# A change to a kernel

A Trainium2 kernel in raw Bass. Each change is traced through the code before it is run; then its result is given, and at the end why.

## The inputs

From the reference program:

~~~python
D_MODEL = 2048
BATCH = 1
SEQ = 256
DEPTH = 1
DEC_BATCH = 8
DEC_SEQ = 4
PAST_LEN = 2048
PAGE_SIZE = 128
BRANCH_W = D_MODEL // 2
N_BRANCH = 5
S5_GROUP = 16
S5_GROUPS = BRANCH_W // S5_GROUP
S5_STATE = 64
HG_HEADS = 8
HG_DK = BRANCH_W // HG_HEADS
HG_DV = BRANCH_W // HG_HEADS
GLA_HEADS = 4
GLA_KEY_W = BRANCH_W // 2
GLA_DK = GLA_KEY_W // GLA_HEADS
GLA_DV = BRANCH_W // GLA_HEADS
GLA_RANK = 16
GLA_GATE_TEMP = 16.0
LRU_BLOCKS = 8
LRU_BW = BRANCH_W // LRU_BLOCKS
CONV_W = 4
LRU_C = 8.0
N_MEM = 256
MEM_HEADS = 4
MEM_HD = BRANCH_W // MEM_HEADS
CHUNK = 64
EPS = 1e-6
IN_SPLITS = (
    ("a_x", BRANCH_W), ("a_g", BRANCH_W),
    ("b_q", BRANCH_W), ("b_f", BRANCH_W), ("b_i", BRANCH_W), ("b_g", BRANCH_W),
    ("c_q", GLA_KEY_W), ("c_k", GLA_KEY_W), ("c_v", BRANCH_W), ("c_r", GLA_RANK), ("c_g", BRANCH_W),
    ("d_x", BRANCH_W), ("d_g", BRANCH_W),
    ("e_q", BRANCH_W), ("e_g", BRANCH_W),
)
IN_WIDTH = sum(w for _, w in IN_SPLITS)
~~~

The reference program's inputs, by name, type and shape:

~~~text
x_prompt: float32 [1, 256, 2048]
x_sample: float32 [8, 4, 2048]
mem_prompt: float32 [1, 256, 2048]
state_s5_re: float32 [1, 8, 64, 64]
state_s5_im: float32 [1, 8, 64, 64]
state_hgrn: float32 [1, 8, 8, 128, 128]
state_gla: float32 [1, 8, 4, 128, 256]
state_rglru: float32 [1, 8, 1024]
state_conv: float32 [1, 8, 3, 1024]
cache_mem_k: float32 [1, 8, 256, 4, 256]
cache_mem_v: float32 [1, 8, 256, 4, 256]
norm_pre: float32 [1, 2048]
norm_post: float32 [1, 2048]
w_in: float32 [1, 2048, 13328]
s5_lam_re: float32 [1, 64, 64]
s5_lam_im: float32 [1, 64, 64]
s5_log_dt: float32 [1, 64]
s5_b_re: float32 [1, 64, 64, 16]
s5_b_im: float32 [1, 64, 64, 16]
s5_c_re: float32 [1, 64, 16, 64]
s5_c_im: float32 [1, 64, 16, 64]
s5_d: float32 [1, 1024]
s5_w_glu: float32 [1, 1024, 1024]
hg_lb_logits: float32 [1, 1024]
hg_norm: float32 [1, 128]
gla_w_up: float32 [1, 16, 512]
gla_b_up: float32 [1, 512]
gla_norm: float32 [1, 256]
conv_w: float32 [1, 4, 1024]
conv_b: float32 [1, 1024]
lru_w_r: float32 [1, 8, 128, 128]
lru_b_r: float32 [1, 1024]
lru_w_i: float32 [1, 8, 128, 128]
lru_b_i: float32 [1, 1024]
lru_lam: float32 [1, 1024]
mem_norm: float32 [1, 2048]
w_mem_k: float32 [1, 2048, 1024]
w_mem_v: float32 [1, 2048, 1024]
w_branch: float32 [1, 5, 1024, 2048]
w_merge: float32 [1, 2048, 10240]
w_out: float32 [1, 2048, 2048]
~~~

## The kernel

This version passes the check below. Parts that the changes do not touch are left out, as marked.

~~~python
from contextlib import ExitStack
import numpy as np
import concourse.bass as bass
from concourse import mybir
F32 = mybir.dt.float32
F32R = mybir.dt.float32r
ACT = mybir.ActivationFunctionType
ALU = mybir.AluOpType
AX = mybir.AxisListType
P = 128
D_MODEL = 2048
SEQ, NB, NT = 256, 8, 4
TS = NB * NT
T = SEQ + TS
KT = D_MODEL // P
W = D_MODEL // 2
WT = W // P
N_MEM = 256
HD = 256
EPS = 1e-6
CHUNK = 64
LRU_C = 8.0
GLA_RANK = 16
UK = 8
SLOTS = 4
BLK = 4
BLOCKS = SEQ // BLK
COLS = T // BLK
N_SEQ = 1 + NB
GATES = 4
HALVES = [64, 32, 16, 8, 4, 2, 1]
ROUND = 12582912.0
TWO_PI = (6.28125, 0.0019350051879882812, 3.0199159819567e-07)
PI_IN = 3.1415925
DIAG, CROSS, FINAL = 7, 7, 8
MERGES = "EDCBA"
# ... lines 37 to 61 left out
ORDER = stream()
ONE_UNIT = ("bE", "bD", "bC", "bB", "bA", "glu")
UNIT, END, TURN, PLACE = {}, {}, {}, {}
# ... lines 65 to 69 left out
N_UNITS = _u
class Chain:
    def __init__(self, eng, sem):
        self.eng, self.sem, self.k = eng, sem, 0
    def link(self, ins):
        ins.then_inc(self.sem, 1)
        self.k += 1
        self.eng.wait_ge(self.sem, self.k)
def build(nc, t):
    ctx = ExitStack()
    with ctx:
        def sb(name, shape, dt=F32, stack=ctx):
            return stack.enter_context(nc.sbuf_tensor(name, shape, dt))
        sems = {}
        def S(name):
            if name not in sems:
                sems[name] = ctx.enter_context(nc.semaphore(name))
            return sems[name]
# ... lines 88 to 108 left out
        gate_t = sb("gate_t", [P, GATES, T])
        a_last = sb("a_last", [P, 2, 32, N_SEQ])
        a_d = sb("a_d", [P, WT])
        a_inj = a_last[:, :, :, 1:N_SEQ]
        lev_mask = levels[:, 0:1024].rearrange("p (l t) -> p l t", t=P)
        kc = acc[:].rearrange("p k t -> p (k t)")[:, 0:2 * NB * N_MEM].rearrange(
            "p (d b m) -> p d b m", d=2, b=NB)
        kT = acc[:].rearrange("p k t -> p (k t)")[:, 2 * NB * N_MEM:].rearrange("p (d m) -> p d m", d=2)
        st = ExitStack()
        br0_hi, br0_lo = sb("br0_hi", [P, WT, T], F32R, st), sb("br0_lo", [P, WT, T], F32R, st)
        st.close()
        sq = sb("sq", [P, KT, T], F32, st)
        st.close()
        z_hi, z_lo = sb("z_hi", [P, WT, T], F32R, st), sb("z_lo", [P, WT, T], F32R, st)
        st.close()
        x_res = sb("x_res", [P, KT, T])
        br1_hi, br1_lo = sb("br1_hi", [P, WT, T], F32R, st), sb("br1_lo", [P, WT, T], F32R, st)
        st.close()
        vc = sb("vc", [P, 2, NB, HD], F32, st)
        vT = sb("vT", [P, 2, N_MEM], F32, st)
        st.close()
        mem = sb("mem", [P, KT, N_MEM], F32, st)
        st.close()
        sb("home1", [P, KT, T])
        e_st = ExitStack()
        m_hi = sb("m_hi", [P, KT, N_MEM], F32R, e_st)
        m_lo = sb("m_lo", [P, KT, N_MEM], F32R, e_st)
        eq = sb("eq", [P, 2, SEQ], F32, e_st)
        eq_own = sb("eq_own", [P, 2, NB, 32], F32, e_st)
        vm = sb("vm", [P, 2, HD], F32, e_st)
        prob = sb("prob", [P, 4, N_MEM], F32, e_st)
        mx = sb("mx", [P, 4], F32, e_st)
        rs = sb("rs", [P, 4], F32, e_st)
        e_gate = gate_t[:].rearrange("p (b v) t -> p b v t", b=2)
        e_th = half_out
        pT = prob[:, 0:2]
        pT_own = prob[:, 2:4].rearrange("p m (h c) -> p m h c", h=2)
        o_own = prob[:, 0:2]
        st_in = sb("st_in", [P, 3, 32], F32, e_st)
        st_cs = sb("st_cs", [P, 2, 32], F32, e_st)
        st_A = sb("st_A", [P, 2, 32], F32, e_st)
        st_z = sb("st_z", [P, 2, 32], F32, e_st)
        st_a, st_th, st_n, st_abs, st_mag, st_den = (
            sb(f"st_{n}", [P, 32], F32, e_st)[:] for n in ("a", "th", "n", "abs", "mag", "den"))
        st_t = sb("st_t", [P, 2, 256], F32, e_st)
        set_up = ExitStack()
        st_w = sb("st_w", [P, 2, 2, 8, 16], F32, set_up)
        st_wide = sb("st_wide", [P, 2, 8, 32], F32, set_up)
        set_up.close()
        st_tab = sb("st_tab", [P, 2, 8, BLOCKS], F32, set_up)
        set_up.close()
        e_st.close()
        st_dt = st_in[:, 2]
        n_st = ExitStack()
        sb("n_pad", [P, KT, N_MEM], F32R, n_st)
        sq_m = sb("sq_m", [P, KT, N_MEM], F32, n_st)
        n_st.close()
        d_st = ExitStack()
        d_cols = sb("d_cols", [P, 8, WT], F32, d_st)
        d_sp = sb("d_sp", [P, 8, WT], F32, d_st)
        d_cbuf = sb("d_cbuf", [P, WT, NB, 3], F32, d_st)
        d_h0 = sb("d_h0", [P, WT, NB], F32, d_st)
        d_w = sb("d_w", [P, WT, 2, P], F32, d_st)
        d_xp = sb("d_xp", [P, SEQ + 3], F32, d_st)
        d_xs = sb("d_xs", [P, NB, NT + 3], F32, d_st)
        xc = sb("xc", [P, T], F32, d_st)
        d_r = sb("d_r", [P, T], F32, d_st)
        d_i = sb("d_i", [P, T], F32, d_st)
        d_a = sb("d_a", [P, T], F32, d_st)
        d_L = sb("d_L", [P, T], F32, d_st)
        d_t = sb("d_t", [P, T], F32, d_st)
        d_u = sb("d_u", [P, T], F32, d_st)
        d_gate = sb("d_gate", [P, T], F32, d_st)
        d_th = sb("d_th", [P, T], F32, d_st)
        d_inj = sb("d_inj", [P, NB], F32, d_st)
        d_hlast = sb("d_hlast", [P, WT, N_SEQ], F32, d_st)
        d_clast = sb("d_clast", [P, WT, N_SEQ, 3], F32, d_st)
        d_hseq, d_out = d_t, d_i
        d_st.close()
        g_st = ExitStack()
        g_X = sb("g_X", [P, 9, T], F32, g_st)
        g_prod = sb("g_prod", [P, 8, P], F32, g_st)
        g_att = sb("g_att", [P, 3, P], F32, g_st)
        g_atts = sb("g_atts", [TS, TS], F32, g_st)
        g_q = sb("g_q", [P, T], F32, g_st)
        g_k = sb("g_k", [P, T], F32, g_st)
        g_g = sb("g_g", [P, T], F32, g_st)
        g_b = sb("g_b", [P, T], F32, g_st)
        g_kT = sb("g_kT", [P, 3, P], F32, g_st)
        g_t = sb("g_t", [P, 4, T], F32, g_st)
        g_eb = sb("g_eb", [P, NB], F32, g_st)
        g_bb = sb("g_bb", [P, 1], F32, g_st)
        g_cols = sb("g_cols", [P, 8], F32, g_st)
        g_lb = sb("g_lb", [P, 4, WT], F32, g_st)
        g_vm = g_prod[0:TS].rearrange("p l t -> p (l t)")
        v_st = ExitStack()
        def values(name, nv):
            return (sb(f"{name}_S0", [P, NB, nv * P], F32, v_st), sb(f"{name}_v", [P, nv, T], F32, v_st),
                    sb(f"{name}_vT", [P, 3, nv * P], F32, v_st), sb(f"{name}_e", [P, nv, T], F32, v_st),
                    sb(f"{name}_o", [P, nv, T], F32, v_st), sb(f"{name}_Sp", [P, nv * P], F32, v_st))
        c_values = values("c", 2)
        g_wu = sb("g_wu", [GLA_RANK, 4, P], F32, v_st)
        g_r = sb("g_r", [GLA_RANK, T], F32, v_st)
        v_st.close()
# ... lines 213 to 237 left out
        w_scratch = nc.dram_tensor("w_scratch", (WT, P, 9, 2, P), F32, kind="Internal").ap()
        tab_scratch = nc.dram_tensor("tab_scratch", (P, 3, 32, BLOCKS), F32, kind="Internal").ap()
        ps = ctx.enter_context(nc.psum_tensor("ps", [P, 8, 512], F32))
# ... lines 241 to 245 left out
        def bank(key):
            return TURN[key] % 2
        def out_of(key, n=T):
            return ps[:, bank(key), 0:n]
        def frees(key):
            return bank_free[bank(key)]
        def wait_block(eng, *key):
            eng.wait_ge(units_done, END[key] + 1)
        def wait_taken(eng, *key):
            eng.wait_ge(bank_free[bank(key)], TURN[key] // 2 + 1)
        def by_seq(ap):
            return ap[:, SEQ:T].rearrange("p (b t) -> p b t", t=NT)
        def home(m):
            return ((br0_hi, br0_lo), (br1_hi, br1_lo))[m % 2] if m < 4 else (br1_hi, br1_lo)
        def heads_before(i, nv):
            return (i, i * 2) if nv == 2 else (i + 4, i + 8)
        block = ctx.enter_context(nc.Block())
        @block.sync
        def _(sp):
# ... lines 265 to 267 left out
            for u in range(N_UNITS):
                slot = u % SLOTS
                if u >= SLOTS:
                    sp.wait_ge(lo_ready, u - SLOTS + 1)
                sp.dma_start(raw[:, slot], t["w"][u].rearrange("p (k c) -> p k c", k=UK)).then_inc(landed[slot], 16)
                if u == SLOTS - 1:
                    for half in range(2):
# ... lines 275 to 277 left out
        def _(pool):
            link = Chain(pool, S("pool_steps")).link
            def load(dst, src, name):
                pool.dma_start(dst, src).then_inc(S(name), 16)
            def tt(op, out, a, b):
                return pool.tensor_tensor(out, a, b, op)
            def ts(out, a, s1, s2, op0, op1=ALU.bypass):
                return pool.tensor_scalar(out, a, s1, s2, op0, op1)
# ... lines 286 to 312 left out
                    link(pool.affine_select(out=mask, in_=mask, compare_op=ALU.is_ge, fill=0.0, base=base,
                                            pattern=[[a * sign, b] for a, b in pattern], channel_multiplier=sign))
            link(pool.memset(eq_own[:], 0.0))
            ts(in_half[:, 1], in_half[:, 0], -1.0, None, ALU.mult).then_inc(S("masks_ready"), 1)
            load(st_in[:], t["a_state"], "a_params")
            load(a_d[:], t["a_d"], "a_params")
            pool.wait_ge(S("a_params"), 32)
            lr, li = st_in[:, 0], st_in[:, 1]
            link(tt(ALU.mult, st_den, lr, lr))
            link(tt(ALU.mult, st_n, li, li))
            tt(ALU.add, st_den, st_den, st_n).then_inc(S("a_square"), 1)
            pool.wait_ge(S("a_square"), 1)
            pool.wait_ge(S("a_dt"), 1)
            link(tt(ALU.mult, st_a, lr, st_dt))
            link(tt(ALU.mult, st_th, li, st_dt))
            link(ts(st_n, st_th, float(1 / (2 * np.pi)), ROUND, ALU.mult, ALU.add))
            link(ts(st_n, st_n, -ROUND, None, ALU.add))
            for part in TWO_PI:
                link(ts(st_abs, st_n, -part, None, ALU.mult))
                link(tt(ALU.add, st_th, st_th, st_abs))
            ts(st_th, st_th, -PI_IN, PI_IN, ALU.max, ALU.min).then_inc(S("a_theta"), 1)
            pool.wait_ge(S("a_trig"), 4)
            pool.wait_ge(S("a_inverse"), 1)
            link(tt(ALU.mult, st_A[:, 0], st_mag, st_cs[:, 0]))
            link(tt(ALU.mult, st_A[:, 1], st_mag, st_cs[:, 1]))
            link(ts(st_abs, st_A[:, 0], -1.0, None, ALU.add))
            for k, (x, y, op) in enumerate(((st_abs, st_A[:, 1], ALU.add), (st_A[:, 1], st_abs, ALU.subtract))):
                link(tt(ALU.mult, st_a, x, lr))
                link(tt(ALU.mult, st_n, y, li))
                link(tt(op, st_a, st_a, st_n))
                link(tt(ALU.mult, st_z[:, k], st_a, st_den))
            def times(dst, src, by, n):
                m = by.shape[2]
                c, s = (by[:, k].unsqueeze(1).unsqueeze(3).to_broadcast([P, 2, m, n]) for k in range(2))
                t1, t2 = (st_t[:, x, 0:2 * m * n].rearrange("p (k a b) -> p k a b", k=2, b=n) for x in range(2))
                tt(ALU.mult, t1, src, c)
                link(tt(ALU.mult, t2, src, s))
                tt(ALU.subtract, dst[:, 0], t1[:, 0], t2[:, 1])
                link(tt(ALU.add, dst[:, 1], t1[:, 1], t2[:, 0]))
            def squared(x):
                link(tt(ALU.mult, st_a, x[:, 0], x[:, 0]))
                link(tt(ALU.mult, st_n, x[:, 1], x[:, 1]))
                link(tt(ALU.mult, x[:, 1], x[:, 0], x[:, 1]))
                link(ts(x[:, 1], x[:, 1], 2.0, None, ALU.mult))
                link(tt(ALU.subtract, x[:, 0], st_a, st_n))
            def keep(q, n, src, minus):
                for k in range(2):
                    if q or n:
                        pool.wait_ge(S(f"w_kept{k}"), (9 * q + n) * 16)
                    wide = st_wide[:, k]
                    link(tt(ALU.mult, wide.rearrange("p s (h c) -> p s h c", h=2),
                            src[:, k].unsqueeze(2).to_broadcast([P, 8, 2, 16]),
                            in_half[:, k if minus else 0].unsqueeze(1).unsqueeze(3).to_broadcast([P, 8, 2, 16])))
                    load(w_scratch[2 * q:2 * q + 2, :, n, k].rearrange("i p c -> p i c"),
                         wide.rearrange("p (i a) c -> p i (a c)", i=2), f"w_kept{k}")
            for q in range(4):
                own = slice(8 * q, 8 * q + 8)
                load(st_w[:, 0], t["a_b"][:, :, own], "a_b_landed")
                pool.wait_ge(S("a_b_landed"), 32 * q + 16)
                times(st_w[:, 1], st_w[:, 0], st_z[:, :, own], 16)
                keep(q, 0, st_w[:, 1], False)
                for p in range(1, 4):
                    times(st_w[:, (p + 1) % 2], st_w[:, p % 2], st_A[:, :, own], 16)
                    keep(q, p, st_w[:, (p + 1) % 2], False)
                load(st_w[:, 1], t["a_c"][:, :, own], "a_b_landed")
                pool.wait_ge(S("a_b_landed"), 32 * q + 32)
                keep(q, 4, st_w[:, 1], True)
                for p in range(1, 5):
                    times(st_w[:, (p + 1) % 2], st_w[:, p % 2], st_A[:, :, own], 16)
                    keep(q, 4 + p, st_w[:, (p + 1) % 2], True)
            for _ in range(2):
                squared(st_A)
                squared(st_cs)
                link(tt(ALU.mult, st_mag, st_mag, st_mag))
            for n in range(2):
                pool.wait_ge(S(f"w_kept{n}"), 36 * 16)
            h0 = st_w[:, 0].rearrange("p k s c -> p (k s c)")[:, 0:128].rearrange("p (k s b) -> p k s b", k=2, b=NB)
            for q in range(4):
                own = slice(8 * q, 8 * q + 8)
                load(h0, t["a_h0"][:, :, own], "a_b_landed")
                pool.wait_ge(S("a_b_landed"), 128 + 16 * q + 16)
                times(a_inj[:, :, own], h0, st_A[:, :, own], NB)
            for q in range(4):
                own = slice(8 * q, 8 * q + 8)
                turn = st_z[:, :, own]
                link(tt(ALU.mult, turn, st_cs[:, :, own], ones[:, 0:16].rearrange("p (k s) -> p k s", k=2)))
                if q:
                    pool.wait_ge(S("tab_kept"), 32 * q)
                link(pool.memset(st_tab[:, 0, :, 0:1], 1.0))
                link(pool.memset(st_tab[:, 1, :, 0:1], 0.0))
                for m in (1, 2, 4, 8, 16, 32):
                    parts = 2 if m == 32 else 1
                    for part in range(parts):
                        half = slice(part * 8 // parts, (part + 1) * 8 // parts)
                        times(st_tab[:, 0:2, half, m:2 * m], st_tab[:, 0:2, half, 0:m], turn[:, :, half], m)
                    if m < 32:
                        a, n = st_a[:, 0:8], st_n[:, 0:8]
                        link(tt(ALU.mult, a, turn[:, 0], turn[:, 0]))
                        link(tt(ALU.mult, n, turn[:, 1], turn[:, 1]))
                        link(tt(ALU.mult, turn[:, 1], turn[:, 0], turn[:, 1]))
                        link(ts(turn[:, 1], turn[:, 1], 2.0, None, ALU.mult))
                        link(tt(ALU.subtract, turn[:, 0], a, n))
                load(tab_scratch[:, 0:2, own], st_tab[:], "tab_kept")
                decays = st_t[:].rearrange("p a (b q) -> p (a b) q", q=BLOCKS)
                link(tt(ALU.mult, decays, st_mag[:, own].unsqueeze(2).to_broadcast([P, 8, BLOCKS]),
                        starts[:, 0:BLOCKS].unsqueeze(1).to_broadcast([P, 8, BLOCKS])))
                load(tab_scratch[:, 2, own], decays, "tab_kept")
            pool.wait_ge(S("tab_kept"), 128)
            pool.wait_ge(S("d_lo"), WT)
            load(t["out_lru"], d_hlast[:], "d_stored")
            load(t["out_conv"], d_clast[:], "d_stored")
            pool.wait_ge(S("d_stored"), 32)
            S0, Sp = c_values[0], c_values[5]
            load(g_cols[:], t["g_cols"], "g_params")
            load(g_lb[:, 0], t["lb"], "g_params")
            load(g_wu[:], t["w_up"], "g_params")
            for i in range(4):
                if i:
                    pool.wait_ge(S("g_stored"), i * 32)
                load(S0[:], t["gla"][i], "g_S0_landed")
                pool.wait_ge(S("g_new"), i + 1)
                load(t["out_gla_s"][i], S0[:], "g_stored")
                pool.wait_ge(S("g_Sp"), i + 1)
                load(t["out_gla_p"][i], Sp[:], "g_stored")
            pool.wait_ge(S("g_stored"), 4 * 32)
            def weights_of(i):
                load(a_w[i % 2][:], w_scratch[i], f"a_w{i % 2}")
            def tables_of(i):
                load(a_tab[:, i % 2], tab_scratch[:, :, 4 * i:4 * i + 4], f"a_tab{i % 2}")
                load(a_h0[:, i % 2], t["a_h0"][:, :, 4 * i:4 * i + 4], f"a_tab{i % 2}")
            S0, Sp = h_values[0], h_values[5]
            pool.wait_ge(S("g_lo"), 8)
            weights_of(0)
            for i in range(8):
                if i:
                    pool.wait_ge(S("g_stored"), i * 32 + 4 * 32)
                load(S0[:], t["hgrn"][i], "g_S0_landed")
                pool.wait_ge(S("g_new"), i + 5)
                load(t["out_hg_s"][i], S0[:], "g_stored")
                pool.wait_ge(S("g_Sp"), i + 5)
                load(t["out_hg_p"][i], Sp[:], "g_stored")
            pool.wait_ge(S("g_stored"), 12 * 32)
            pool.wait_ge(S("g_lo"), 16)
            tables_of(0)
            pool.memset(a_H[:, :, :, :, 0:1], 0.0).then_inc(S("a_H_clear"), 1)
            weights_of(1)
            tables_of(1)
            for i in range(2, WT):
                pool.wait_ge(S("a_H_ready"), i - 1)
                pool.wait_ge(S("a_h0_placed"), i - 1)
                tables_of(i)
                pool.wait_ge(S("a_y_done"), i - 1)
                weights_of(i)
            pool.wait_ge(S("a_z_lo"), WT)
            load(t["out_s5"], a_last[:], "a_stored")
            wait_block(pool, "glu", WT - 1)
            load(x_res[:], t["x"], "res_landed")
            for q in range(4):
                ks = slice(q * KT // 4, (q + 1) * KT // 4)
                pool.wait_ge(S("y_ready"), q + 1)
                load(t["out_y"][:, ks], acc[:, ks], "y_stored")
            pool.wait_ge(S("a_stored"), 16)
            pool.wait_ge(S("y_stored"), 64)
        @block.scalar
        def _(act):
            state = {"u": 0}
            def f(out, in_, func, sem, **kw):
                act.activation(out, in_, func, **kw).then_inc(sem if not isinstance(sem, str) else S(sem), 1)
            def upto(last):
                for u in range(state["u"], min(last + 1, N_UNITS)):
                    slot = u % SLOTS
                    act.wait_ge(landed[slot], (u // SLOTS + 1) * 16)
                    if u >= SLOTS:
                        act.wait_ge(units_done, u - SLOTS + 1)
                    f(w_hi[:, slot], raw[:, slot], ACT.Copy, hi_ready)
                state["u"] = max(state["u"], last + 1)
            def gate(x, n):
                g = MERGES.index(x) * KT + n
                wait_block(act, "g" + x, n)
                if g >= GATES:
                    act.wait_ge(merge_done, g - GATES + 1)
                f(gate_t[:, g % GATES], out_of(("g" + x, n)), ACT.Tanh, frees(("g" + x, n)), scale=0.5)
            def load(dst, src, name):
                act.dma_start(dst, src).then_inc(S(name), 16)
            def ahead(*key):
                upto(END[ORDER[PLACE[key] + 2]])
            def query(n):
                ahead("eq", n)
                wait_block(act, "eq", n)
                if n >= 2:
                    act.wait_ge(S("e_scores"), n // 2 * 2)
                else:
                    act.wait_ge(S("masks_ready"), 1)
                src = ps[:, bank(("eq", n))]
                f(eq[:, n % 2], src[:, 0:SEQ], ACT.Copy, "e_q", scale=HD ** -0.5)
                f(eq_own[:, n % 2, :, 0:NT], by_seq(src), ACT.Copy, frees(("eq", n)), scale=HD ** -0.5)
            def half_gate(n):
                ahead("eg", n)
                wait_block(act, "eg", n)
                if n:
                    wait_taken(act, "eg", n - 1)
                f(e_th[:], out_of(("eg", n)), ACT.Tanh, "e_th", scale=0.5)
# ... lines 515 to 554 left out
            for i in range(4):
# ... lines 556 to 591 left out
                for v in range(2):
                    if i < 3:
                        query(2 * i + 2 + v)
                    else:
                        ahead("gE", v)
                        if v == 0:
                            act.wait_ge(S("e_lo"), 3)
                        gate("E", v)
                act.wait_ge(S("e_pt"), i + 1)
# ... lines 601 to 618 left out
            ahead("gE", 2)
            act.wait_ge(S("e_lo"), 4)
            gate("E", 2)
            act.wait_ge(S("d_abs_lam"), 1)
# ... lines 623 to 654 left out
            def heads_of(i, nv):
                n, v0 = heads_before(i, nv)
                def w(name, per=1, k=1):
                    act.wait_ge(S("g_" + name), n * per + k)
                def wv(name, k):
                    act.wait_ge(S("g_" + name), v0 + k)
                return w, wv
            def split_values(i, nv, vals):
                w, _ = heads_of(i, nv)
                w("vt")
                for tt in range(2):
                    f(vals[2][:, tt], ps[:, 2 + tt, 0:nv * P], ACT.Copy, "g_vT")
                f(vals[2][0:TS, 2], ps[0:TS, 4, 0:nv * P], ACT.Copy, "g_vT")
            def distances(i, nv):
                w, _ = heads_of(i, nv)
                w("D")
                f(g_X[:, 0:5, 0:SEQ], g_X[:, 0:5, 0:SEQ], ACT.Exp, "g_E")
                f(g_X[:, 5:9, :], g_X[:, 5:9, :], ACT.Exp, "g_E")
                f(g_eb[:], by_seq(g_b)[:, :, NT - 1], ACT.Exp, "g_E")
            def turned_keys(i, nv):
                w, _ = heads_of(i, nv)
                w("kt")
                f(g_kT[:, 0:2], ps[:, 5, 0:2 * P].rearrange("p (a b) -> p a b", a=2), ACT.Copy, "g_kT")
                f(g_kT[0:TS, 2], ps[0:TS, 5, 2 * P:3 * P], ACT.Copy, "g_kT")
                f(g_att[:, 1], ps[:, 6, 0:P], ACT.Copy, "g_cross_out")
            def squares(i, nv, vals):
                w, _ = heads_of(i, nv)
                w("o")
                for v in range(nv):
                    f(vals[4][:, v], ps[:, 2 + v, 0:T], ACT.Square, "g_sq")
                w("Sp_raw")
                if i or nv == 1:
                    w("stored", 32, 0)
                f(vals[5][:], ps[:, 4, 0:nv * P], ACT.Copy, "g_Sp")
            def inverse_root(i, nv):
                w, _ = heads_of(i, nv)
                w("ssq")
                f(g_t[:, 2], ps[:, 7, 0:T], ACT.Ln, "g_ln_ms", scale=1.0 / (nv * P), bias=eps[:])
                w("ln_ms")
                f(g_t[:, 3], g_t[:, 2], ACT.Exp, "g_rstd", scale=-0.5)
            def high_outputs(i, nv, vals, hi):
                _, wv = heads_of(i, nv)
                for v in range(nv):
                    wv("out", v + 1)
                    f(hi[:, i * nv + v:i * nv + v + 1, :], vals[4][:, v:v + 1], ACT.Copy, "g_hi")
            u0 = UNIT["cr", 0]
            upto(u0 + 2)
            act.wait_ge(S("g_params"), 48)
            wait_block(act, "cr", 0)
            act.wait_ge(S("tab_kept"), 128)
            f(g_r[:], ps[0:GLA_RANK, bank(("cr", 0)), 0:T], ACT.Copy, frees(("cr", 0)))
            act.wait_ge(S("lb_shift"), 1)
            f(g_lb[:, 2], g_lb[:, 1], ACT.Exp, "lb_exp")
            for i in range(4):
                vals = c_values
                u0 = UNIT["ck", i]
                upto(u0 + 3)
                act.wait_ge(S("c_z"), i + 1)
                if i:
                    act.wait_ge(S("g_rstd"), i)
                bias = g_cols[:, i + 4:i + 5]
                f(g_t[:, 0], ps[:, 7, 0:T], ACT.Abs, "c_abs", bias=bias)
                f(g_t[:, 2], ps[:, 7, 0:T], ACT.Identity, "c_zb", bias=bias)
# ... lines 718 to 801 left out
            def inputs_of(i):
                wait_block(act, "ax", i)
                if i >= 2:
                    act.wait_ge(S("a_y_done"), i - 1)
                f(a_ud[:, i % 2], out_of(("ax", i)), ACT.Copy, frees(("ax", i)))
            def weights_of(i):
                act.wait_ge(S("a_prep"), i + 1)
                for half in range(2):
                    f(a_B[:, 2 * half:2 * half + 2], ps[:, 4 + half].rearrange("p (n k s) -> p n k s", n=2, k=2), ACT.Copy, "a_B")
                act.wait_ge(S(f"a_tab{i % 2}"), 32 * (i // 2 + 1))
                f(a_H[:, i % 2, :, :, BLOCKS:COLS], a_h0[:, i % 2], ACT.Copy, "a_h0_placed")
            def outputs_of(i):
                act.wait_ge(S("a_y_done"), i + 1)
                if i:
                    act.wait_ge(S("a_z_lo"), i)
                f(a_y[:], ps[:, 6, 0:T], ACT.Copy, "a_y")
                f(a_gs[:], ps[:, 6, 0:T], ACT.Square, "a_y")
            def soft(i):
                act.wait_ge(S("a_inner"), i + 1)
                f(a_th, a_gs[:], ACT.Tanh, "a_tanh", scale=float(np.sqrt(2 / np.pi)))
            def high_inputs(i):
                act.wait_ge(S("a_z2"), i + 1)
                f(z_hi[:, i:i + 1, :], a_th.unsqueeze(1), ACT.Copy, "a_z_hi", scale=0.5)
# ... lines 825 to 888 left out
        def _(dve):
            link = Chain(dve, S("dve_steps")).link
            state = {"u": 0}
            def sg(ins, name):
                ins.then_inc(S(name) if isinstance(name, str) else name, 1)
            def mul(out, a, b):
                return dve.tensor_tensor(out, a, b, ALU.mult)
            def add(out, a, b):
                return dve.tensor_tensor(out, a, b, ALU.add)
            def sub(out, a, b):
                return dve.tensor_tensor(out, a, b, ALU.subtract)
            def ts(out, a, s1, s2, op0, op1=ALU.bypass):
                return dve.tensor_scalar(out, a, s1, s2, op0, op1)
            def stt(out, a, s, b, op0, op1):
                return dve.scalar_tensor_tensor(out=out, in0=a, scalar=s, in1=b, op0=op0, op1=op1)
            def upto(last):
                for u in range(state["u"], min(last + 1, N_UNITS)):
                    slot = u % SLOTS
                    dve.wait_ge(hi_ready, u + 1)
                    sg(sub(w_lo[:, slot], raw[:, slot], w_hi[:, slot].bitcast(F32)), lo_ready)
                state["u"] = max(state["u"], last + 1)
            def low(dst, src, scale, high):
                return stt(dst, src, scale, high.bitcast(F32), ALU.mult, ALU.subtract)
            def weigh(x, n):
                m = MERGES.index(x)
                g = m * KT + n
                wait_block(dve, "b" + x, n)
                wait_taken(dve, "g" + x, n)
                if g:
                    dve.wait_ge(merge_done, g)
                key = ("b" + x, n)
                sg(stt(half_out[:], gate_t[:, g % GATES], 1.0, out_of(key), ALU.add, ALU.mult), frees(key))
                wait_taken(dve, *key)
                dst, src = acc[:, n], half_out[:]
                if m == 0:
                    ins = ts(dst, src, 0.5, None, ALU.mult)
                else:
                    ins = stt(dst, src, 0.5, dst, ALU.mult, ALU.add)
                sg(ins, merge_done)
# ... lines 928 to 934 left out
            def normed(q):
                for k in range(4 * q, 4 * q + 4):
                    sg(stt(acc[:, k], acc[:, k], norm_cols[:, 0, k:k + 1], rstd[:], ALU.mult, ALU.mult), "normed")
            def split(q):
                ks = slice(q * 4, q * 4 + 4)
                dve.wait_ge(S("high"), q + 1)
                sg(sub(h_lo[:, ks], acc[:, ks], h_hi[:, ks].bitcast(F32)), "split")
# ... lines 942 to 958 left out
            def gated(n):
                key = ("eg", n)
                dve.wait_ge(S("e_th"), n + 1)
                if n >= 4:
                    dve.wait_ge(S("e_lo"), n // 2 - 1)
                sg(stt(e_gate[:, n // 2 % 2, n % 2], e_th[:], 1.0, out_of(key), ALU.add, ALU.mult), frees(key))
            for half in range(2):
# ... lines 966 to 975 left out
            for i in range(4):
# ... lines 977 to 1004 left out
                dve.wait_ge(S("e_out"), i + 1)
                sg(low(br0_lo[:, 2 * i:2 * i + 2, :], e_gate[:, i % 2], 0.5, br0_hi[:, 2 * i:2 * i + 2, :]), "e_lo")
            dve.wait_ge(S("d_params"), 64)
            lam = d_cols[:, 7]
# ... lines 1009 to 1081 left out
            def silu(nth, key, e):
                dve.wait_ge(S("g_ge"), nth)
                link(ts(e, e, 1.0, None, ALU.add))
                link(dve.reciprocal(e, e))
                sg(mul(e, e, out_of(key)), frees(key))
            def halves(ap, h):
                n = T if 2 * h <= NT else SEQ
                return ap[:, 0:n].rearrange("p (b two h) -> p b two h", two=2, h=h), n // (2 * h)
            def heads_of(i, nv):
                n, v0 = heads_before(i, nv)
                def w(name, per=1, k=1):
                    dve.wait_ge(S("g_" + name), n * per + k)
                def wv(name, k):
                    dve.wait_ge(S("g_" + name), v0 + k)
                return w, wv
            def level_distances(ls):
                for l in ls:
                    h = HALVES[l]
                    (bv, n), (xv, _) = halves(g_b, h), halves(g_X[:, l], h)
                    mid = bv[:, :, 0, h - 1:h].to_broadcast([P, n, h])
                    if h == CHUNK:
                        dve.tensor_copy(xv[:, :, 1], bv[:, :, 1])
                    else:
                        sub(xv[:, :, 1], bv[:, :, 1], mid)
                    ins = sub(xv[:, :, 0], mid, bv[:, :, 0])
                link(ins)
# ... lines 1108 to 1122 left out
            def keys_and_queries(ls):
                for l in ls:
                    h = HALVES[l]
                    (xv, _), (qv, _), (kv, _) = halves(g_X[:, l], h), halves(g_q, h), halves(g_k, h)
                    mul(xv[:, :, 1], xv[:, :, 1], qv[:, :, 1])
                    ins = mul(xv[:, :, 0], xv[:, :, 0], kv[:, :, 0])
                return ins
            def end_keys_and_queries():
                cross, final = g_X[:, CROSS], g_X[:, FINAL]
                mul(cross[:, 0:P], cross[:, 0:P], g_k[:, 0:P])
                mul(cross[:, P:T], cross[:, P:T], g_q[:, P:T])
                sg(mul(final, final, g_k[:]), "g_X")
            def attention(i, nv, n):
                w, _ = heads_of(i, nv)
                w("levels", 3, 1 + 2 * n)
                link(mul(g_prod[:].rearrange("p l t -> p (l t)"), ps[:, 2:4].rearrange("p a t -> p (a t)"),
                         levels[:, 0:1024]))
                sg(dve.tensor_reduce(g_att[:, 2 * n], g_prod[:].rearrange("p l t -> p t l"), AX.X, ALU.add), "g_att")
                w("att", 3, 1 + 2 * n)
                if n == 0:
                    w("levels", 3, 2)
                    own = g_prod[0:TS, 0:3, 0:TS]
                    link(mul(own, ps[0:TS, 4, 0:3 * TS].rearrange("p (l t) -> p l t", t=TS), lev_mask[0:TS, 5:8, 0:TS]))
                    sg(dve.tensor_reduce(g_atts[:], own.rearrange("p l t -> p t l"), AX.X, ALU.add), "g_att")
                    w("att", 3, 2)
            def own_values(i, nv, vals, half):
                w, wv = heads_of(i, nv)
                n = NB // nv
                if half:
                    wv("up", half)
                else:
                    w("vT", 3, 3)
                sg(mul(g_vm.rearrange("p (b v) -> p b v", v=nv * P),
                       vals[2][0:TS, 2].unsqueeze(1).to_broadcast([TS, n, nv * P]),
                       in_seq[:, half * n:(half + 1) * n].unsqueeze(2).to_broadcast([TS, n, nv * P])), "g_vm")
            def new_states(i, nv, vals, half):
                w, wv = heads_of(i, nv)
                n = NB // nv
                wv("up", half + 1)
                if half == 0:
                    w("o")
                for b in range(n):
                    s = vals[0][:, half * n + b]
                    ins = stt(s, s, g_eb[:, half * n + b:half * n + b + 1], up[:, b * nv * P:(b + 1) * nv * P],
                              ALU.mult, ALU.add)
                sg(ins, "g_new" if half == nv - 1 else "g_half_new")
            def outputs(i, nv, vals):
                w, _ = heads_of(i, nv)
                w("rstd")
                for v in range(nv):
                    link(mul(vals[4][:, v], ps[:, 2 + v, 0:T], g_t[:, 3]))
                    gain = g_cols[:, v:v + 1] if nv == 2 else g_cols[:, 2:3]
                    sg(stt(vals[4][:, v], vals[4][:, v], gain, vals[3][:, v], ALU.mult, ALU.mult), "g_out")
            def low_outputs(i, nv, vals, hi, lo):
                _, wv = heads_of(i, nv)
                for v in range(nv):
                    wv("out", v + 1)
                    wv("hi", v + 1)
                    br = slice(i * nv + v, i * nv + v + 1)
                    sg(low(lo[:, br, :], vals[4][:, v:v + 1], 1.0, hi[:, br, :]), "g_lo")
            weigh("E", 15)
            dve.wait_ge(S("g_params"), 48)
            sg(sub(g_lb[:, 1], g_lb[:, 0], g_lb[:, 0]), "lb_shift")
            upto(UNIT["cr", 0] + 3)
            dve.wait_ge(S("lb_exp"), 1)
            link(dve.reciprocal(g_lb[:, 3], g_lb[:, 2]))
            link(mul(g_lb[:, 3], g_lb[:, 3], g_lb[:, 2]))
            link(sub(g_lb[:, 0], g_lb[:, 3], g_lb[:, 3]))
            link(ts(g_lb[:, 1], g_lb[:, 0], -1.0, 1.0, ALU.mult, ALU.add))
            for i in range(4):
                vals = c_values
                u0 = UNIT["ck", i]
                if i:
                    weigh("D", 4 * i - 1)
                upto(u0 + 3)
                dve.wait_ge(S("c_l1"), i + 1)
                link(stt(g_g[:], g_t[:, 2], 0.0, g_t[:, 3], ALU.min, ALU.subtract))
                link(ts(g_g[:], g_g[:], 1.0 / 16.0, None, ALU.mult))
                link(dve.tensor_tensor_scan(g_b[:], chunks[:], g_g[:], 0.0, ALU.mult, ALU.add))
                upto(u0 + 4)
                level_distances((0, 1, 2, 3))
                upto(u0 + 5)
                level_distances((4, 5, 6))
                end_distances()
                upto(u0 + 9)
                w, _ = heads_of(i, 2)
                w("E", 3, 3)
                wait_taken(dve, "cq", i)
                keys_and_queries((0, 1, 2, 3))
                upto(u0 + 10)
                keys_and_queries((4, 5, 6))
                end_keys_and_queries()
                upto(u0 + 13)
                attention(i, 2, 0)
                upto(u0 + 14)
                silu(2 * i + 1, ("cg", 2 * i), vals[3][:, 0])
                upto(u0 + 15)
                attention(i, 2, 1)
                own_values(i, 2, vals, 0)
                upto(u0 + 16)
                silu(2 * i + 2, ("cg", 2 * i + 1), vals[3][:, 1])
                upto(u0 + 17)
                new_states(i, 2, vals, 0)
                own_values(i, 2, vals, 1)
                upto(u0 + 18)
                weigh("D", 4 * i)
                new_states(i, 2, vals, 1)
                outputs(i, 2, vals)
                upto(u0 + 20)
# ... lines 1232 to 1236 left out
            for i in range(8):
# ... lines 1238 to 1252 left out
                sg(ts(g_t[:, 0], g_g[:], -1.0, 40.0, ALU.mult, ALU.min), "b_kz")
                bound, rest = g_lb[:, 0, i:i + 1], g_lb[:, 1, i:i + 1]
                dve.wait_ge(S("b_em"), i + 1)
                sg(ts(g_t[:, 1], g_t[:, 1], bound, rest, ALU.mult, ALU.add), "b_mixed")
# ... lines 1257 to 1283 left out
            def taps(i):
                dve.wait_ge(S("a_prep"), i + 1)
                raw_taps = ps[:, 7].rearrange("p (n g c) -> p n g c", n=4, g=8)
                link(mul(a_K[:].rearrange("p n (g c) -> p n g c", g=8), raw_taps,
                         in_group[:].unsqueeze(1).unsqueeze(3).to_broadcast([P, 4, 8, 16])))
                sg(stt(a_K[:, 0], ident[:], a_d[:, i:i + 1], a_K[:, 0], ALU.mult, ALU.add), "a_K")
# ... lines 1290 to 1319 left out
            def inner(i):
                dve.wait_ge(S("a_y"), 2 * i + 2)
                link(ts(a_gs[:], a_gs[:], 0.044715, 1.0, ALU.mult, ALU.add))
                sg(mul(a_gs[:], a_gs[:], a_y[:]), "a_inner")
            def soft(i):
                dve.wait_ge(S("a_tanh"), i + 1)
                sg(stt(a_th, a_th, 1.0, a_y[:], ALU.add, ALU.mult), "a_z2")
                dve.wait_ge(S("a_z2"), i + 1)
                link(mul(zg[:, i:i + 1, :], a_th.unsqueeze(1), a_gate[:].unsqueeze(1)))
                dve.wait_ge(S("a_z_hi"), i + 1)
                sg(low(z_lo[:, i:i + 1, :], a_th.unsqueeze(1), 0.5, z_hi[:, i:i + 1, :]), "a_z_lo")
# ... lines 1331 to 1385 left out
        def _(pe):
            def mm(out, a, b, start=True, stop=True):
                return pe.matmul(out, a, b, start=start, stop=stop)
            def sg(ins, name):
                ins.then_inc(S(name) if isinstance(name, str) else name, 1)
            def project(key, x_hi, x_lo, n=T, wait_x=()):
# ... lines 1392 to 1395 left out
                for u in range(n_units):
                    slot = (UNIT[key] + u) % SLOTS
                    pe.wait_ge(lo_ready, UNIT[key] + u + 1)
                    for k in range(UK):
# ... lines 1400 to 1402 left out
                        first, last = kt == 0, kt == n_units * UK - 1
                        mm(out, w_hi[:, slot, k], x_hi[:, kt], first, False)
                        mm(out, w_lo[:, slot, k], x_hi[:, kt], False, False)
                        ins = mm(out, w_hi[:, slot, k], x_lo[:, kt], False, last)
                    sg(ins, units_done)
            def h(name, n):
                project((name, n), h_hi, h_lo)
            def gate(x, n):
                h("g" + x, n)
            def branch(x, n):
                project(("b" + x, n), *home(MERGES.index(x)))
# ... lines 1414 to 1489 left out
            for i in range(WT):
# ... lines 1491 to 1506 left out
                else:
                    pe.wait_ge(S("e_lo"), 4)
                    branch("E", 0)
                branch("E", 2 * i + 1)
            def heads_of(i, nv):
                n, v0 = heads_before(i, nv)
                def w(name, per=1, k=1):
                    pe.wait_ge(S("g_" + name), n * per + k)
                def wv(name, k):
                    pe.wait_ge(S("g_" + name), v0 + k)
                return w, wv
            def turn_values(i, nv, vals, key):
                w, wv = heads_of(i, nv)
                wait_taken(pe, *key)
                if i or nv == 1:
                    wv("out", 0)
                    w("new", 1, 0)
                    w("Sp", 1, 0)
                for v in range(nv):
                    for tt in range(2):
                        pe.transpose(ps[:, 2 + tt, v * P:(v + 1) * P], vals[1][:, v, tt * P:(tt + 1) * P], ident[:])
                    ins = pe.transpose(ps[0:TS, 4, v * P:(v + 1) * P], vals[1][:, v, SEQ:T], ident[:])
                sg(ins, "g_vt")
            lev = ps[:, 2:4].rearrange("p a (l t) -> p (a l) t", t=P)
            def pairs(tok):
                for l in range(7):
                    mm(lev[:, l], g_X[:, l, tok], g_X[:, l, tok])
                sg(mm(lev[:, DIAG], g_k[:, tok], g_q[:, tok]), "g_levels")
            def first_pairs(i, nv):
                w, _ = heads_of(i, nv)
                w("X")
                w("vT", 3, 3)
                pairs(slice(0, P))
                for n, (a, b) in enumerate(((g_X[:, 5], g_X[:, 5]), (g_X[:, 6], g_X[:, 6]), (g_k, g_q))):
                    ins = mm(ps[0:TS, 4, n * TS:(n + 1) * TS], a[:, SEQ:T], b[:, SEQ:T])
                sg(ins, "g_levels")
                mm(ps[:, 6, 0:P], g_X[:, CROSS, 0:P], g_X[:, CROSS, P:2 * P])
                for tt in range(2):
                    pe.transpose(ps[:, 5, tt * P:(tt + 1) * P], g_X[:, FINAL, tt * P:(tt + 1) * P], ident[:])
                sg(pe.transpose(ps[0:TS, 5, 2 * P:3 * P], g_X[:, FINAL, SEQ:T], ident[:]), "g_kt")
            def second_pairs(i, nv):
                w, _ = heads_of(i, nv)
                w("att", 3, 1)
                pairs(slice(P, 2 * P))
            def mixed(i, nv, vals):
# ... lines 1552 to 1554 left out
                w("cross_out")
                pe.wait_ge(S("g_S0_landed"), n * 16 + 16)
                for v in range(nv):
                    out, val = ps[:, 2 + v], lambda m: vals[2][:, m, v * P:(v + 1) * P]
# ... lines 1559 to 1568 left out
            def updates(i, nv, half):
                w, wv = heads_of(i, nv)
                wv("vm", half + 1)
                if half:
                    pe.wait_ge(S("g_half_new"), i + 1)
                mm(ps[:, 5], g_kT[0:TS, 2], g_vm[:, 0:512])
                sg(mm(ps[:, 6], g_kT[0:TS, 2], g_vm[:, 512:1024]), "g_up")
            def sum_squares(i, nv, vals):
                _, wv = heads_of(i, nv)
                wv("sq", nv)
                for v in range(nv):
                    ins = mm(ps[:, 7, 0:T], ones[:], vals[4][:, v], v == 0, v == nv - 1)
                sg(ins, "g_ssq")
            h("cr", 0)
            for i in range(4):
                if i == 0:
                    pe.wait_ge(S("g_params"), 48)
                    wait_taken(pe, "cr", 0)
                else:
                    w, _ = heads_of(i, 2)
                    w("rstd", 1, 0)
                sg(mm(ps[:, 7, 0:T], g_wu[:, i], g_r[:]), "c_z")
                h("ck", i)
                h("cq", i)
                h("cv", 2 * i)
                h("cv", 2 * i + 1)
                turn_values(i, 2, c_values, ("cv", 2 * i + 1))
                gate("D", 4 * i)
                first_pairs(i, 2)
                h("cg", 2 * i)
                second_pairs(i, 2)
                h("cg", 2 * i + 1)
                mixed(i, 2, c_values)
                updates(i, 2, 0)
                if i == 0:
                    pe.wait_ge(S("d_lo"), WT)
                branch("D", 4 * i)
                sum_squares(i, 2, c_values)
                updates(i, 2, 1)
                gate("D", 4 * i + 1)
# ... lines 1609 to 1646 left out
            def by_block(ap):
                return ap.rearrange("p (q j) -> p q j", j=BLK)
            def inputs(i):
                wait_taken(pe, "ax", i)
                pe.wait_ge(S("a_B"), 2 * i + 2)
                u = by_block(a_ud[:, i % 2])
                for k in range(2):
                    for n in range(4):
                        for pair in range(4):
                            rows = slice(32 * pair, 32 * pair + 32)
                            ins = mm(ps[:, 2 + pair, k * COLS:(k + 1) * COLS], a_B[rows, n, k], u[rows, :, BLK - 1 - n],
                                     n + k == 0, n + k == BLK)
                sg(ins, "a_S")
# ... lines 1660 to 1710 left out
SPLITS = (("a_x", W), ("a_g", W), ("b_q", W), ("b_f", W), ("b_i", W), ("b_g", W), ("c_q", W // 2), ("c_k", W // 2),
          ("c_v", W), ("c_r", GLA_RANK), ("c_g", W), ("d_x", W), ("d_g", W), ("e_q", W), ("e_g", W))
NAMES = {"eq": "e_q", "eg": "e_g", "dx": "d_x", "dg": "d_g", "cq": "c_q", "ck": "c_k", "cv": "c_v", "cg": "c_g",
         "hf": "b_f", "hq": "b_q", "hi": "b_i", "hg": "b_g", "ax": "a_x", "ag": "a_g"}
def blocks(w):
    rows, cols = w.shape
    return w.reshape(rows // (UK * P), UK, P, cols // P, P).transpose(3, 0, 2, 1, 4).reshape(cols // P, -1, P, UK * P)
def tiles(a):
    a = a.reshape(*a.shape[:-1], -1, P)
    return np.moveaxis(np.moveaxis(a, -1, 0), -1, 1)
def layout(x):
# ... lines 1722 to 1730 left out
    wb.update(ek=blocks(g["w_mem_k"]), ev=blocks(g["w_mem_v"]), cr=blocks(low_rank), glu=blocks(g["s5_w_glu"]),
              out=blocks(g["w_out"]))
# ... lines 1733 to 1737 left out
    def cache(a):
        return a.reshape(NB, N_MEM, 4, HD).transpose(2, 0, 1, 3)
# ... lines 1740 to 1745 left out
    out = {
# ... lines 1747 to 1752 left out
        "d_w": np.stack([g["lru_w_r"], g["lru_w_i"]], 2).transpose(1, 0, 2, 3),
        "g_cols": np.concatenate([tiles(g["gla_norm"]), tiles(g["hg_norm"]), tiles(g["hg_norm"]), tiles(g["gla_b_up"])], 1),
        "lb": tiles(g["hg_lb_logits"]),
        "w_up": g["gla_w_up"].reshape(GLA_RANK, 4, P),
        "gla": g["state_gla"].transpose(1, 2, 0, 3), "hgrn": g["state_hgrn"].transpose(1, 2, 0, 3),
        "a_state": np.stack([states(flat(g["s5_lam_re"])), states(flat(g["s5_lam_im"])),
                             states(np.repeat(g["s5_log_dt"], 64))], 1),
# ... lines 1760 to 1764 left out
OUTPUTS = {"out_y": (P, KT, T), "out_mem_k": (4, P, 2, N_MEM), "out_mem_v": (4, P, 2, N_MEM),
# ... lines 1766 to 1768 left out
def kernel(**inputs):
# ... lines 1770 to 1773 left out
    t = {name: nc.dram_tensor(f"in_{name}", a.shape, F32, kind="ExternalInput").ap() for name, a in arrays.items()}
    t.update({name: nc.dram_tensor(name, shape, F32, kind="ExternalOutput").ap() for name, shape in OUTPUTS.items()})
# ... lines 1776 to 1791 left out
~~~

## The check

Each version is built for the chip and then run in the instruction-level simulator with its race detector on. The run must end, and the outputs must be finite and agree with the reference within bounds. A version can fail by a data race, a semaphore race, a deadlock, NaN or inf, wrong values, a read of memory that it has not written, or a refusal by the build. The simulator fills memory that was never written with NaN and refuses most reads of bytes that still belong to an earlier tile.

## Change 1, to the kernel above

~~~diff
--- before.py
+++ after.py
@@ -153,7 +153,7 @@
         st_t = sb("st_t", [P, 2, 256], F32, e_st)
         set_up = ExitStack()
         st_w = sb("st_w", [P, 2, 2, 8, 16], F32, set_up)
-        st_wide = sb("st_wide", [P, 2, 8, 32], F32, set_up)
+        st_wide = sb("st_wide", [P, 3, 8, 32], F32, set_up)
         set_up.close()
         st_tab = sb("st_tab", [P, 2, 8, BLOCKS], F32, set_up)
         set_up.close()
@@ -357,14 +357,15 @@
                 link(tt(ALU.subtract, x[:, 0], st_a, st_n))
             def keep(q, n, src, minus):
                 for k in range(2):
-                    if q or n:
-                        pool.wait_ge(S(f"w_kept{k}"), (9 * q + n) * 16)
-                    wide = st_wide[:, k]
+                    turn, slot = divmod(2 * (9 * q + n) + k, 3)
+                    if turn:
+                        pool.wait_ge(S(f"w_kept{slot}"), turn * 16)
+                    wide = st_wide[:, slot]
                     link(tt(ALU.mult, wide.rearrange("p s (h c) -> p s h c", h=2),
                             src[:, k].unsqueeze(2).to_broadcast([P, 8, 2, 16]),
                             in_half[:, k if minus else 0].unsqueeze(1).unsqueeze(3).to_broadcast([P, 8, 2, 16])))
                     load(w_scratch[2 * q:2 * q + 2, :, n, k].rearrange("i p c -> p i c"),
-                         wide.rearrange("p (i a) c -> p i (a c)", i=2), f"w_kept{k}")
+                         wide.rearrange("p (i a) c -> p i (a c)", i=2), f"w_kept{slot}")
             for q in range(4):
                 own = slice(8 * q, 8 * q + 8)
                 load(st_w[:, 0], t["a_b"][:, :, own], "a_b_landed")
@@ -384,8 +385,8 @@
                 squared(st_A)
                 squared(st_cs)
                 link(tt(ALU.mult, st_mag, st_mag, st_mag))
-            for n in range(2):
-                pool.wait_ge(S(f"w_kept{n}"), 36 * 16)
+            for n in range(3):
+                pool.wait_ge(S(f"w_kept{n}"), 24 * 16)
             h0 = st_w[:, 0].rearrange("p k s c -> p (k s c)")[:, 0:128].rearrange("p (k s b) -> p k s b", k=2, b=NB)
             for q in range(4):
                 own = slice(8 * q, 8 * q + 8)
@@ -418,18 +419,19 @@
                         starts[:, 0:BLOCKS].unsqueeze(1).to_broadcast([P, 8, BLOCKS])))
                 load(tab_scratch[:, 2, own], decays, "tab_kept")
             pool.wait_ge(S("tab_kept"), 128)
+            S0, Sp = c_values[0], c_values[5]
+            load(g_cols[:], t["g_cols"], "g_params")
+            load(g_lb[:, 0], t["lb"], "g_params")
+            load(g_wu[:], t["w_up"], "g_params")
+            load(S0[:], t["gla"][0], "g_S0_landed")
             pool.wait_ge(S("d_lo"), WT)
             load(t["out_lru"], d_hlast[:], "d_stored")
             load(t["out_conv"], d_clast[:], "d_stored")
             pool.wait_ge(S("d_stored"), 32)
-            S0, Sp = c_values[0], c_values[5]
-            load(g_cols[:], t["g_cols"], "g_params")
-            load(g_lb[:, 0], t["lb"], "g_params")
-            load(g_wu[:], t["w_up"], "g_params")
             for i in range(4):
                 if i:
                     pool.wait_ge(S("g_stored"), i * 32)
-                load(S0[:], t["gla"][i], "g_S0_landed")
+                    load(S0[:], t["gla"][i], "g_S0_landed")
                 pool.wait_ge(S("g_new"), i + 1)
                 load(t["out_gla_s"][i], S0[:], "g_stored")
                 pool.wait_ge(S("g_Sp"), i + 1)
@@ -1181,6 +1183,7 @@
                     br = slice(i * nv + v, i * nv + v + 1)
                     sg(low(lo[:, br, :], vals[4][:, v:v + 1], 1.0, hi[:, br, :]), "g_lo")
             weigh("E", 15)
+            dve.wait_ge(S("d_stored"), 32)
             dve.wait_ge(S("g_params"), 48)
             sg(sub(g_lb[:, 1], g_lb[:, 0], g_lb[:, 0]), "lb_shift")
             upto(UNIT["cr", 0] + 3)
~~~

### Trace

1. The diff, hunk by hunk.
 - `st_wide` grows from [P,2,8,32] to [P,3,8,32], 1024 bytes more per partition.
 - `keep` rotates over three slots and over semaphores `w_kept0..2`.
 - The closing wait covers three semaphores at 24*16.
 - The loads of `g_cols`, `g_lb[:, 0]` and `g_wu`, plus the first `S0`, move ahead of `pool.wait_ge(S("d_lo"), WT)` and of the `d_stored` stores.
 - Inside the loop, the `S0` load runs only for i>0.
 - DVE gains `dve.wait_ge(S("d_stored"), 32)` before `g_params`.

2. Slot rotation. The index is 2*(9q+n)+k. Index 0 gives turn 0, slot 0; index 2 gives slot 2; index 3 gives turn 1, slot 0, with a wait for 16. A middle trip, q=2 n=0 k=0, is index 36: turn 12, slot 0, wait 192, after 12 earlier loads from that slot. The last index, 71, gives turn 23, slot 2, wait 368. Each slot carries 24 loads, which matches `24 * 16`. Each semaphore has one DMA in flight at most, so a full count means that DMA landed.

3. Can the wider `st_wide` be overwritten by `st_tab` early? Offsets are taken from the start of the `e_st` region.
 - `m_hi` 0..16384, `m_lo` ..32768, `eq` ..34816, `eq_own` ..36864, `vm` ..38912, `prob` ..43008, `mx` and `rs` ..43056.
 - `st_in` ..43456, then `st_cs`, `st_A`, `st_z` ..44224, six small buffers ..44992, `st_t` ..47040.
 - `st_w` 47040..49088, `st_wide` now ..52160, `st_tab` 47040..51136.

 The three-semaphore wait precedes the first `st_tab` write, so that overlap is ordered. The region's high point rises from 51136 to 52160. The total cannot be formed, because lines 88 to 108 and 213 to 237 are left out, and growth is 1 KiB.

4. Counts of the moved loads. `g_params` still gets three loads, 48. `g_S0_landed` gets one load for i=0 before the loop and one for each later i, so PE's `n * 16 + 16` is unchanged. `S0[0]` is not loaded twice.

5. Do the moved destinations touch `d_` buffers that are still live? The `d_` sizes sum as follows: 512 for `d_cols` and `d_sp`, 768, 256, 8192 for `d_w`, 1036, 224, nine times 1152, 32, 288, 864. The end is 22560. In `g_st`, `g_X` ends at 10368, `g_prod` at 14464, `g_att` at 16000, `g_atts` at 16128, `g_q..g_b` at 20736, `g_kT` at 22272, `g_t` at 26880, `g_eb` and `g_bb` at 26916, `g_cols` at 26976 and `g_lb` at 27104. Then `c_S0` lies at 27104..35296, and `g_wu` at 46304..48352. All four destinations are above 22560, so the D buffers are not hit.

6. `g_params` used to imply `d_stored`; does anything else rely on that? `d_hlast` and `d_clast` lie at 21408..22560, under `g_kT` and the head of `g_t[:, 0]`. DVE now waits for `d_stored` before `lb_shift`. ACT writes `g_r` (48352 and up, clear of D), then waits for `lb_shift`, and only afterwards writes `g_t[:, 0]`. PE writes only PSUM. The new DVE wait thus carries the order to both writers. No cycle appears: `d_stored` needs `d_lo`, which DVE has already raised before `weigh("E", 15)`.

7. `g_wu` at 46304..48352 lies over `st_t` and over `st_w`/`st_tab`. Those are pool's own buffers, and the DMAs reading `st_tab` and `decays` are covered by `pool.wait_ge(S("tab_kept"), 128)`. The last `times` writes are linked. This overlap closes.

8. `c_S0` at 27104..35296 lies over the upper part of `m_lo` (16384..32768), all of `eq` (32768..34816) and the first 480 bytes or so of `eq_own`; `g_cols` and `g_lb` lie in `m_lo` as well. Who reads those late? The queries are written by ACT: `f(eq[:, n % 2], src[:, 0:SEQ], ACT.Copy, "e_q", ...)`, for pairs up to n=7 in the trip i=2, and the scores of the fourth head read them after that. In the old order `d_lo` at WT=8 stood in front of the load. DVE raises it after its wait for `e_out` and its four `e_lo` steps, so E was over.

9. What stands in front of the load now? Pool's waits back from there are `tab_kept`, `a_b_landed` and `w_kept0..2`, all raised by pool's own DMAs, then its chain semaphore. The only ones from other engines are `a_inverse`, `a_trig` at 4 and `a_dt` at 1. These concern `st_den`, the sine, cosine and magnitude values, and the step size. None names `e_scores`, `e_pt`, `e_out` or `e_lo`.

10. Could `a_trig` itself stand after the fourth head's scores on ACT? The ACT lines that raise it are left out. Its inputs come from pool at the start (`a_theta`), and pool needs it before the whole long set-up. Buffers for the set-up lie at 43072 and above, clear of E's and D's working buffers, so the layout lets set-up run beside E. An ordering through it would require ACT to hold the trig back past the last `eq` read by PE, and no printed line shows that.

11. Would elapsed time settle it? Pool's set-up is long: 72 `keep` steps, 32 complex products for weights, then tables. E may well be finished by then. Slowness is not an order, though: engines run in parallel and synchronise only through semaphores, as the Trainium skill's architecture page ("The Big Picture") states. The DMA write of `S0` against PE's reads of `eq` and `m_lo` stays without a printed ordering.

12. PSUM bank 7 for `c_z`: PE still waits for `cr` to be taken by ACT, whose copy follows ACT's earlier D reads in program order. DVE's D reads are partly unseen and give no printed finding.

13. Weighing. Rotation, counts, the D overlap and the `d_stored` hand-over all close. The riskiest access is pool's early DMA into `c_S0`, `g_cols` and `g_lb`, which reuses `m_lo`, `eq` and `eq_own` once the wait on `d_lo` has moved behind it. The printed lines leave no edge from E's readers to it, apart from the unseen places of `a_trig`, `a_inverse` and `a_dt`. The forecast is a data race, with a pass remaining possible if one of those places supplies the order.

Verdict before the run: it fails with a data race (chance of passing: 42 in 100).

### Result

The version failed with a data race.

~~~text
RaceCondition: Single-core race (core 0)
WRITE(g_cols) without proper synchronization with prior op READ(m_lo) which is PE instruction #1729, but this WRITE is only synchronized with PE instructions through #212. The current op is SDMA packets on SWDGE queue 0 (qPoolDynamic) engines 0,1,2,3,4,5,6,7,8,9,10,11,12,13,14,15 (#95 on engine 0).
Prior Instruction I-11085 :  PE Matmult out=[dt.float32@ps_set+512:[[4096, 128], [1, 256]]] in=[dt.float32r@m_lo_set+2560:[[4096, 128], [1, 256]], dt.float32r@w_hi_set+3328:[[4096, 128], [1, 128]]] start_tensor_calc=False stop_tensor_calc=False tile_size=(128, 128) tile_position=(0, 0) 
Current Instruction I-2234 :  PL DMACopy wait:S[tab_kept]>=128 out=[dt.float32@g_cols_set:[[8, 128], [1, 8]]] in=[dt.float32@in_g_cols_set:[[8, 128], [1, 8]]] queue=qPoolDynamic mode=Copy oob_is_err=True cce_op=AluOpType.bypass single_packet=False ant_dge_precooked=False  update:S[g_params]+=16
~~~

## Trying a fix

Steps 8 and 9 found it. The `g_cols` write, bytes 26944 to 26976, falls inside `m_lo`, which PE instruction #1729 reads; pool, waiting only for `tab_kept` at 128, knows PE through #212. Waiting for the fourth `e_lo` restores the edge ahead of `d_lo`.

~~~diff
--- before.py
+++ after.py
@@ -420,4 +420,5 @@
                 load(tab_scratch[:, 2, own], decays, "tab_kept")
             pool.wait_ge(S("tab_kept"), 128)
+            pool.wait_ge(S("e_lo"), 4)
             S0, Sp = c_values[0], c_values[5]
             load(g_cols[:], t["g_cols"], "g_params")
~~~

DVE raises the fourth `e_lo` after `e_out` at 4 and after reading the last head's `br0_hi`, whose values depend on PE's reads of `m_lo`, `eq` and `eq_own`. All early destinations then lie on finished buffers. The wait adds no cycle, since pool formerly waited for the later `d_lo`. The remaining risk is a left-out D reader, of PSUM bank 7 for instance, that relied on `g_params` implying `d_lo`. A pass is the likelier end. Chance of passing: 82 in 100.

The patched version passed the check.

The pass confirms that the wait orders the early loads after E's readers. The patched version was not run on a chip. The patch cures the fault and keeps the loads ahead of `d_lo`. It gives up their overlap with E's tail, for `g_wu` too, which lies over no E buffer outside pool's set-up. That `e_out` follows PE's reads of `m_lo`, `eq` and `eq_own` rests partly on left-out lines, so it was a guess there.

## Why change 1 failed

Engines are ordered only through semaphores, as the Trainium skill's "The Big Picture" states. In the passing kernel `pool.wait_ge(S("d_lo"), WT)` stood before `load(g_cols[:], t["g_cols"], "g_params")`, and the D work that raises it follows the E work on DVE. A chip could overwrite memory rows that PE still has to read; pool's long set-up may hide it (not run).

The trace in hindsight. The forecast was right. Steps 8 and 9 decided it and hold: the moved loads land on `m_lo`, `eq` and `eq_own`, and none of pool's remaining waits names E's work. Recounted: `c_S0` at 27104..35296, the D buffers ending at 22560, slot waits 192 and 368, and 24 loads per slot all hold. Step 10 rested on left-out ACT lines; the race report settles it, since `a_trig` supplies no sufficient order. Step 8 placed `g_cols` in `m_lo` but followed only the readers of `eq`; step 11 named PE's reads of both. The patched version's pass supports steps 2, 4, 5 and 6 in the simulator: rotation, counts, D overlap and the `d_stored` hand-over.

To carry over. When a DMA load is moved ahead of a semaphore wait in a kernel whose buffers reuse bytes, lay out the offsets of every earlier stack over its destination, and check that the remaining waits, directly or through a chain, cover the last reads and writes of each, not only the stack the removed wait names.
